# A change to a kernel

A Trainium2 kernel in raw Bass. Each change is traced through the code before it is run; then its result is given, and at the end why.

## The inputs

From the reference program:

~~~python
D_MODEL = 1024
BATCH = 1
SEQ = 512
DEPTH = 2
A_WIDTH = 512
A_GROUPS = 8
A_CHUNK = 128
B_HEADS = 8
B_NOPE = 64
B_ROPE = 32
B_VDIM = 64
B_QK = B_NOPE + B_ROPE
B_Q_LORA = 384
B_KV_LORA = 256
Q_BLOCK = 128
ROPE_BASE = 10000.0
C_HEADS = 8
C_DK = 64
C_DV = 64
C_CONV = 4
C_CHUNK = 64
C_QKV = C_HEADS * (2 * C_DK + C_DV)
C_Z = C_HEADS * C_DV
N_BRANCH = 3
BRANCH_WIDTH = 512
D_FF = 4 * D_MODEL
EPS = 1e-6
SPLIT_SIZES = (A_WIDTH, A_WIDTH, B_Q_LORA, B_KV_LORA, B_ROPE, C_QKV, C_Z, C_HEADS, C_HEADS, N_BRANCH * D_MODEL)
D_IN = 2 * A_WIDTH + B_Q_LORA + B_KV_LORA + B_ROPE + C_QKV + C_Z + 2 * C_HEADS + N_BRANCH * D_MODEL
kernel_name = "hybrid_gated_gmlp_mla_deltanet"
_drawn_inputs = setup_inputs
def setup_inputs(seed: int = 0) -> dict:
    key = jax.random.key(seed)
    ks = jax.random.split(key, 24)
    f32 = jnp.float32
    def nrm(k, shape, scale):
        return jax.random.normal(k, shape, f32) * scale
    def gain(k, shape):
        return 1.0 + 0.02 * jax.random.normal(k, shape, f32)
    x = jax.random.normal(ks[0], (BATCH, SEQ, D_MODEL), f32)
    offset = jax.random.randint(ks[1], (BATCH, 1), 0, 4096, dtype=jnp.int32)
    positions = offset + jnp.arange(SEQ, dtype=jnp.int32)[None, :]
    dt = jnp.exp(jax.random.uniform(ks[15], (DEPTH, C_HEADS), f32) * (jnp.log(0.1) - jnp.log(0.001)) + jnp.log(0.001))
    return {
        "x": x,
        "positions": positions,
        "norm1_g": gain(ks[2], (DEPTH, D_MODEL)),
        "w_in": nrm(ks[3], (DEPTH, D_MODEL, D_IN), D_MODEL ** -0.5),
        "sgu_norm_g": gain(ks[4], (DEPTH, A_WIDTH)),
        "w_spatial": nrm(ks[5], (DEPTH, A_GROUPS, A_CHUNK, A_CHUNK), A_CHUNK ** -0.5),
        "b_spatial": gain(ks[6], (DEPTH, A_GROUPS, A_CHUNK)),
        "q_lat_norm_g": gain(ks[7], (DEPTH, B_Q_LORA)),
        "w_q_up": nrm(ks[8], (DEPTH, B_Q_LORA, B_HEADS * B_QK), B_Q_LORA ** -0.5),
        "kv_lat_norm_g": gain(ks[9], (DEPTH, B_KV_LORA)),
        "w_kv_up": nrm(ks[10], (DEPTH, B_KV_LORA, B_HEADS * (B_NOPE + B_VDIM)), B_KV_LORA ** -0.5),
        "q_norm_g": gain(ks[11], (DEPTH, B_QK)),
        "k_norm_g": gain(ks[12], (DEPTH, B_QK)),
        "conv_w": nrm(ks[13], (DEPTH, C_CONV, C_QKV), C_CONV ** -0.5),
        "a_log": jnp.log(jax.random.uniform(ks[14], (DEPTH, C_HEADS), f32, 1.0, 16.0)),
        "dt_bias": dt + jnp.log(-jnp.expm1(-dt)),
        "o_norm_g": gain(ks[16], (DEPTH, C_DV)),
        "w_branch": nrm(ks[17], (DEPTH, N_BRANCH, BRANCH_WIDTH, D_MODEL), BRANCH_WIDTH ** -0.5),
        "w_out": nrm(ks[18], (DEPTH, D_MODEL, D_MODEL), D_MODEL ** -0.5),
        "norm2_g": gain(ks[19], (DEPTH, D_MODEL)),
        "w_ff1": nrm(ks[20], (DEPTH, D_MODEL, D_FF), D_MODEL ** -0.5),
        "w_ff2": nrm(ks[21], (DEPTH, D_FF, D_MODEL), D_FF ** -0.5),
    }
def setup_inputs(seed=0):
    import zlib
    import numpy as np
    out = dict(_drawn_inputs(seed))
    spreads = {}
    factors = {'norm1_g': 2.69,
     'sgu_norm_g': 8.0,
     'b_spatial': 6.48,
     'q_lat_norm_g': 8.0,
     'kv_lat_norm_g': 8.0,
     'q_norm_g': 8.0,
     'k_norm_g': 8.0,
     'o_norm_g': 6.561}
    for name, (base, spread) in spreads.items():
        noise = np.random.default_rng([zlib.crc32(name.encode()), seed]).standard_normal(out[name].shape)
        drawn = base * np.exp(spread * noise) if base else spread * noise
        out[name] = __import__('jax').numpy.asarray(drawn.astype(out[name].dtype))
    for name, factor in factors.items():
        out[name] = (out[name] * factor).astype(out[name].dtype)
    return out
~~~

## The kernel

This version passes the check below. Parts that the changes do not touch are left out, as marked.

~~~python
from contextlib import ExitStack
import numpy as np
import concourse.bass as bass
from concourse import mybir
F32 = mybir.dt.float32
F32R = mybir.dt.float32r
I32 = mybir.dt.int32
BF16 = mybir.dt.bfloat16
ALU = mybir.AluOpType
ACT = mybir.ActivationFunctionType
AX = mybir.AxisListType
P = 128
DEPTH = 2
SEQ = 512
D = 1024
TT = SEQ // P
KD = D // P
A_WIDTH, A_GROUPS = 512, 8
HEADS = 8
PAIRS = HEADS // 2
# ... lines 21 to 23 left out
CHUNK, CDIM = 64, 64
CHUNKS = SEQ // CHUNK
# ... lines 26 to 42 left out
def chains(step):
    return [(par, step - par) for par in range(2) if 0 <= step - par < CHUNKS]
TILES = (
    [("misc", 0)]
    + [("k", j) for j in range(4)] + [("q", j) for j in range(4)] + [("v", j) for j in range(4)]
    + [("lat", j) for j in range(5)] + [("z", j) for j in range(4)] + [("av", j) for j in range(3)]
    + [("gate2", d) for d in range(KD)] + [("av", 3)]
    + [("au", j) for j in range(4)] + [("gate1", d) for d in range(KD)]
    + [("gate0", d) for d in range(KD)]
)
TILE_NO = {t: n for n, t in enumerate(TILES)}
def unit_order():
    order = []
    for t in TILES:
        if t == ("av", 3):
            order += [("kvup", c) for c in range(2)]
        order.append(t)
        if t == ("av", 3):
# ... lines 61 to 69 left out
U = len(UNITS)
UCOLS = 1024
RAW, RING = 2, 4
FF0 = UNIT_NO[("ff1", 0)]
assert U % RING == 0 and FF0 % RING == 0
CST = {}
_at = 0
for _name, _n in (("ident", P), ("incl", P), ("ind", PAIRS * 8), ("block", P), ("ones", P), ("causal", P), ("tril", P),
                  ("freq", ROPE // 2), ("pair", PAIRS * P), ("sel", HEADS * P), ("strict", P), ("level", 6 * P), ("reset", SEQ)):
    CST[_name] = (_at, _at + _n)
    _at += _n
# ... lines 81 to 87 stand in the diff
                  ("qg", ROPE), ("kg", ROPE), ("qgt", 1), ("kgt", 1), ("alog", 1), ("dt", 1), ("bsp", P), ("wsp", A_GROUPS * P)):
    PRM[_name] = (_at, _at + _n)
    _at += _n
NPRM = _at
ROUND = 1.5 * 2.0 ** 23
TWO_PI = (6.28125, 8117 * 2.0 ** -22, 2 * np.pi - 6.28125 - 8117 * 2.0 ** -22)
ROPE_STEPS = 16
class Steps:
    def __init__(self):
        self.n = 0
    def next(self):
        self.n += 1
        return self.n
class PerLayer:
    unit_split = U; unit_done = U
    x_stored = 16; prm_loaded = 16; x_loaded = 16
    h_lo = 16; x_copied = 16; sq_ready = 16; acc_step = 14; stat_summed = 2; rl_done = 2; rstd_ready = 2
    act_tile = 12; csq_ready = 8; csq_summed = 8
    soft_abs = 1; soft_ln = 1; soft_done = 1; decay_rows = 1; g_turned = 1; g_token = 1; cum_done = 1; ln_done = 1; egl_done = 1
    weights_done = 1; rows_split = 1; a_turned = 1; c_turned = 1; b_turned = 1; a_rows = 1; c_rows = 1; bsplit_ready = 1; token_done = 1
    expo_done = 8; decay_done = 8; gram_done = 8; gated_done = 8; k_turned = 4; v_turned = 4; tok_scaled = 8
    qk_bcast = 8; qk_exp = 8; kqe_done = 8
    lanes_in = 1; lanes_zero = 1; lanes_set = 1; inv_step = 62; inv_placed = 3
    lower_done = 4; lower_copied = 4; corner_done = 4; corner_placed = 4
    state_zero = 1; ws_done = 8; r_ready = 8; tr_done = 9; vnew_done = 9; supd_done = 8; sdec_done = 7; state_done = 8; o_done = 9; o_copied = 9
    osq_ready = 4; osum_ready = 4; o_root = 4; oinv_ready = 4; on_done = 4; o_token_turned = 4
    z_scaled = 4; z_ready = 4; oval_ready = 4; bval_ready = 4; b_hi = 10; b_lo = 10
    gate_scaled = 24; y_read = 24; m_ready = 8; m_hi = 8; m_lo = 8
    lsq_ready = 5; lsq_step = 5; lln_done = 2; linv_ready = 2; lat_val = 5; lat_hi = 5; lat_lo = 5; kr_turned = 1; kr_copied = 1; kr_placed = 1
    up_done = 12; up_copied = 16; rope_tables = 1; qkss_ready = 2; qk_root = 2; qkr_ready = 2; qk_scaled = 1; rope_first = 3; rope_second = 3; rope_high = 3; qk_ready = 3; qk_turned = 8
    qk_copied_a = 6; qk_copied_v = 2
    score_done = 32; row_max = 32; max_done = 32; prob_done = 32; pT_done = 32; pT_copied = 32; pv_done = 16
    pinv_ready = 4; inv_spread = 4; inv_copied = 4; ob_ready = 4
    av_ready = 4; asq_ready = 4; asq_step = 4; ainv_ready = 1; au_ready = 4; av_scaled = 4; av_turned = 4; vtok_ready = 4
    wsp_masked = 1; wsp_turned = 2; wsp_copied = 2; sv_done = 4
    sums_full = 30; x_added = 40; relu_done = 32; f_hi = 32; f_lo = 32; fsq_step = 32
    bank_read = 27
def hybrid_trunk(nc, stream, params, x, positions, constants, out):
    with ExitStack() as ctx:
        def sb(name, shape, dt=F32):
            return ctx.enter_context(nc.sbuf_tensor(name, shape, dt))
        def sem(name):
            return ctx.enter_context(nc.semaphore(name))
        identb, causalb = sb("identb", [P, P], BF16), sb("causalb", [P, P], BF16)
        krope, trig = sb("krope", [P, TT, ROPE]), sb("trig", [P, 2, TT, ROPE // 2])
        sb("front", [P, (FRONT - 1536) // 4])
        hHi, hLo = sb("hHi", [P, KD, SEQ], F32R), sb("hLo", [P, KD, SEQ], F32R)
# ... lines 135 to 138 left out
        headr, pairr = sb("headr", [P, HEADS, P], F32R), sb("pairr", [P, 2, PAIRS, P], F32R)
# ... lines 140 to 143 left out
        eglb, expa = sb("eglb", [P, PAIRS, CHUNKS + 1]), sb("expa", [HEADS, 1])
# ... lines 145 to 150 left out
        sb("back", [P, BACK // 4])
        def at(kib, name, shape, dt=F32):
# ... lines 153 to 157 left out
        selin = at(32, "selin", [STACK, (PAIRS + HEADS) * P])
        xT, merged = at(0, "xT", [P, KD, SEQ]), at(16, "merged", [P, KD, SEQ])
# ... lines 160 to 164 left out
        kqT, vT = at(0, "kqT", [P, 2, PAIRS, SEQ]), at(16, "vT", [P, PAIRS, SEQ])
# ... lines 166 to 171 left out
        kqe = at(24, "kqe", [P, PAIRS, TT, 2, 2, CHUNK])
# ... lines 173 to 176 left out
        r, vnew = at(56, "r", [P, PAIRS, 64]), at(58, "vnew", [P, 2, PAIRS, 64])
        state, sdec = at(88, "state", [P, PAIRS, 64]), at(90, "sdec", [P, PAIRS, 64])
# ... lines 179 to 196 left out
        ps = ctx.enter_context(nc.psum_tensor("ps", [P, 8, 512], F32))
# ... lines 198 to 214 left out
        acc_step, stat_summed, rl_done, rstd_ready = sem("acc_step"), sem("stat_summed"), sem("rl_done"), sem("rstd_ready")
        act_tile, csq_ready, csq_summed = sem("act_tile"), sem("csq_ready"), sem("csq_summed")
        soft_abs, soft_ln, soft_done, cum_done = sem("soft_abs"), sem("soft_ln"), sem("soft_done"), sem("cum_done")
        decay_rows, g_turned, g_token, ln_done = sem("decay_rows"), sem("g_turned"), sem("g_token"), sem("ln_done")
        egl_done, weights_done, rows_split = sem("egl_done"), sem("weights_done"), sem("rows_split")
        a_turned, c_turned, b_turned = sem("a_turned"), sem("c_turned"), sem("b_turned")
        a_rows, c_rows, bsplit_ready, token_done = sem("a_rows"), sem("c_rows"), sem("bsplit_ready"), sem("token_done")
        expo_done, decay_done, gram_done, gated_done = sem("expo_done"), sem("decay_done"), sem("gram_done"), sem("gated_done")
        k_turned, v_turned, tok_scaled = sem("k_turned"), sem("v_turned"), sem("tok_scaled")
        qk_bcast, qk_exp, kqe_done = sem("qk_bcast"), sem("qk_exp"), sem("kqe_done")
        lanes_in, lanes_zero, lanes_set = sem("lanes_in"), sem("lanes_zero"), sem("lanes_set")
        inv_step, inv_placed = sem("inv_step"), sem("inv_placed")
        lower_done, lower_copied, corner_done = sem("lower_done"), sem("lower_copied"), sem("corner_done")
        corner_placed = sem("corner_placed")
        state_zero, ws_done, r_ready, tr_done = sem("state_zero"), sem("ws_done"), sem("r_ready"), sem("tr_done")
        vnew_done, supd_done, sdec_done, state_done = sem("vnew_done"), sem("supd_done"), sem("sdec_done"), sem("state_done")
        o_done, o_copied = sem("o_done"), sem("o_copied")
        osq_ready, osum_ready, o_root, oinv_ready = sem("osq_ready"), sem("osum_ready"), sem("o_root"), sem("oinv_ready")
        on_done, o_token_turned = sem("on_done"), sem("o_token_turned")
        z_scaled, gate_scaled = sem("z_scaled"), sem("gate_scaled")
        z_ready, oval_ready, bval_ready = sem("z_ready"), sem("oval_ready"), sem("bval_ready")
        b_hi, b_lo = sem("b_hi"), sem("b_lo")
        y_read, m_ready, m_hi, m_lo = sem("y_read"), sem("m_ready"), sem("m_hi"), sem("m_lo")
        lsq_ready, lsq_step, linv_ready, lat_val = sem("lsq_ready"), sem("lsq_step"), sem("linv_ready"), sem("lat_val")
        lln_done = sem("lln_done")
        lat_hi, lat_lo, kr_turned, kr_copied = sem("lat_hi"), sem("lat_lo"), sem("kr_turned"), sem("kr_copied")
        kr_placed = sem("kr_placed")
        rope_tables, qk_scaled, row_max_done = sem("rope_tables"), sem("qk_scaled"), sem("row_max_done")
        rope_first, rope_high, rope_second = sem("rope_first"), sem("rope_high"), sem("rope_second")
# ... lines 244 to 257 left out
        vector_step, scalar_step = sem("vector_step"), sem("scalar_step")
        bank_read = [sem(f"bank_read{bank}") for bank in range(2)]
        per = PerLayer
# ... lines 261 to 304 left out
        def _(pe):
            pe.wait_ge(ident_in, 16)
            for layer in range(DEPTH):
                mm = nc.tensor.matmul
                def S(n):
                    return ps[:, 2 + n]
                def passes(o, l, lc, r, rc, start, stop):
                    (lh, ll), (rh, rl) = l, r
                    mm(o, lh[lc], rh[rc], start=start, stop=False)
                    mm(o, lh[lc], rl[rc], start=False, stop=False)
                    return mm(o, ll[lc], rh[rc], start=False, stop=stop)
                def turn_x():
                    for d in range(KD):
# ... lines 318 to 326 left out
                def sum_stream(norm):
                    pe.wait_ge(acc_step, 7 * norm + 7)
                    pe.wait_ge(tables_in, 64)
                    mm(S(2), c("ones"), acc[:], start=True, stop=True).then_inc(stat_summed, 1)
# ... lines 331 to 357 left out
                def project(tile, steps=range(KD)):
                    n, u = TILE_NO[tile], UNIT_NO[tile]
                    if steps[0] == 0:
                        if n >= 2:
                            pe.wait_ge(bank_read[n % 2], layer * per.bank_read + n // 2)
                        pe.wait_ge(unit_split, layer * per.unit_split + u + 1)
                    slot = u % RING
                    for k in steps:
                        if n == 0:
                            pe.wait_ge(h_lo, layer * per.h_lo + k + 1)
                        last = passes(bank_of(n), (wHi, wLo), np.s_[:, slot, k * P:(k + 1) * P], (hHi, hLo), np.s_[:, k], k == 0, k == KD - 1)
                    if steps[-1] == KD - 1:
                        last.then_inc(unit_done, 1)
                def sum_squares(i):
                    pe.wait_ge(csq_ready, layer * per.csq_ready + i + 1)
                    for t in range(TT):
                        at = (i // 4 * TT + t) * HEADS + 2 * (i % 4)
                        last = mm(S(0)[:, at:at + 2], csq[:, i % 2, t * P:(t + 1) * P], c("ind", i % 4, 8)[:, 2 * (i % 4):2 * (i % 4) + 2],
# ... lines 376 to 383 left out
                def cumulate():
                    pe.wait_ge(g_token, layer * per.g_token + 1)
                    pe.wait_ge(tri_done, 1)
                    mm(S(2)[:, 0:32], tri[:], gtok[:, :, 0:HEADS], start=True, stop=True)
                    mm(S(2)[:, 32:64], c("block"), gtok[:, :, 0:HEADS], start=True, stop=True)
                    for par in range(2):
                        last = mm(S(1)[64 * par:64 * par + 64, 256:288], c("ones")[:, 0:64], gone[:, :, :, par::2], start=True, stop=True)
# ... lines 391 to 397 left out
                def exponents(tt, par):
                    m = 2 * tt + par
                    e = S(4 + par)
# ... lines 401 to 406 left out
                    mm(e, identr[:], inclr[:].unsqueeze(1).broadcast_to([P, 8, CHUNK]), start=True, stop=False)
                    mm(e, bsplit[:, tt * P:(tt + 1) * P], headr[:, par::2, 0:CHUNK].unsqueeze(2).broadcast_to([P, PAIRS, 2, CHUNK]),
                       start=False, stop=False)
                    for j in range(PAIRS):
                        last = mm(e[:, j * P:(j + 1) * P], headr[:, 2 * j + par], rowsr[:, tt], start=False, stop=j == 3)
                    last.then_inc(expo_done, 1)
                def gram(tt):
# ... lines 414 to 417 left out
                    for j in range(PAIRS):
                        for par in range(2):
                            half = np.s_[64 * par:64 * par + 64]
                            for ch in range(2):
                                ts = np.s_[tt * P + 64 * ch:tt * P + 64 * ch + 64]
                                last = mm(S(par)[64 * ch:64 * ch + 64, j * P:(j + 1) * P], kqT[half, 0, j, ts], kqT[half, :, j, ts],
                                          start=True, stop=True)
                    last.then_inc(gram_done, 2)
                def prep(tt):
# ... lines 427 to 434 left out
                    for j in range(PAIRS):
                        last = nc.tensor.transpose(S(pair)[:, j * P:(j + 1) * P], kqT[:, 0, j, ts], ident)
                    last.then_inc(k_turned, 1)
                    for j in range(PAIRS):
                        last = nc.tensor.transpose(S(pair + 1)[:, j * P:(j + 1) * P], vT[:, j, ts], ident)
                    last.then_inc(v_turned, 1)
                def spread_rows(n):
# ... lines 442 to 445 left out
                    mm(S(2 + n % 2), pairr[:, n % 2, n // 2], rowsr[:].rearrange("p t k s -> p (t k s)"), start=True, stop=True
# ... lines 447 to 457 left out
                def lower_products():
                    pe.wait_ge(inv_placed, layer * per.inv_placed + 1)
                    pe.wait_ge(linv_ready, layer * per.linv_ready + 2)
                    pe.wait_ge(kr_copied, layer * per.kr_copied + 1)
                    for hf in range(2):
                        for n in range(16):
                            g = 16 * hf + n
                            tt, h = divmod(g, HEADS)
                            for ch in range(2):
                                last = mm(S(2 + 2 * hf + ch)[64 * ch + 32:64 * ch + 64, 32 * n:32 * n + 32],
                                          gated[64 * ch:64 * ch + 32, tt, 0, h, 32:64], upper[64 * ch:64 * ch + 32, g], start=True, stop=True)
                        last.then_inc(lower_done, 2)
                        project(("z", 3), range(4 * hf, 4 * hf + 4))
# ... lines 471 to 476 stand in the diff
                            tt, h = divmod(g, HEADS)
                            for ch in range(2):
# ... lines 479 to 485 stand in the diff
                    cs = lambda par: np.s_[64 * par:64 * par + 64]
                    if step == 0:
# ... lines 488 to 507 stand in the diff
                            h = 2 * j + par
# ... lines 509 to 522 stand in the diff
                                    h = 2 * j + par
# ... lines 524 to 533 stand in the diff
                            hs = np.s_[64 * (m % 2):64 * (m % 2) + 64]
                            last = mm(S(step % 2)[hs, j * 64:j * 64 + 64], gated[hs, m // 2, 1, 2 * j + par], vnew[hs, step % 2, j],
                                      start=m == 0 and j == 0, stop=j == PAIRS - 1, skip_group_check=True)
                    last.then_inc(o_done, 1)
                def turn_delta_output(tt):
                    pe.wait_ge(on_done, layer * per.on_done + tt + 1)
                    if tt >= 2:
                        pe.wait_ge(oval_ready, layer * per.oval_ready + tt - 1)
                    for j in range(PAIRS):
                        last = nc.tensor.transpose(S(4 + tt % 2)[:, j * P:(j + 1) * P], o_tm[:, tt, j * P:(j + 1) * P], ident)
                    last.then_inc(o_token_turned, 1)
                def branch_out(br, first, beside=None):
                    for d2 in range(4):
                        if d2 == 0 and first == 0:
                            project((f"gate{br}", 0), range(0, 2))
                            turn_delta_output(2)
                            project((f"gate{br}", 0), range(2, 6))
                            turn_delta_output(3)
                            project((f"gate{br}", 0), range(6, KD))
                        else:
                            project((f"gate{br}", 2 * d2))
                        if d2 == 0 and first == 1:
                            sum_av()
                        project((f"gate{br}", 2 * d2 + 1))
# ... lines 558 to 572 left out
                if layer == 0:
                    turn_x()
                    for k in range(6):
                        project(("misc", 0), range(k, k + 1))
                        project(("k", 0), range(k, k + 1))
                    sum_stream(0)
                    project(("misc", 0), range(6, KD))
                    project(("k", 0), range(6, KD))
                else:
                    project(("misc", 0))
                    sum_stream(2 * layer)
                for i in range(12):
                    if i or layer:
                        project((("k", "q", "v")[i // 4], i % 4))
# ... lines 587 to 600 left out
                for j in range(5):
                    if j == 1:
                        project(("lat", 1), range(0, 2))
                        prep(0)
                        project(("lat", 1), range(2, KD))
                    else:
                        project(("lat", j))
                    if 1 <= j < 4:
                        prep(j)
                project(("z", 0))
# ... lines 611 to 614 left out
                for j in range(5):
                    pe.wait_ge(lsq_ready, layer * per.lsq_ready + j + 1)
                    last = mm(S(2 if j < 3 else 3), c("ones"), lsq[:, j % 2], start=j in (0, 3), stop=j in (2, 4))
                    last.then_inc(lsq_step, 1)
                project(("z", 1))
                project(("z", 2))
                lower_products()
                corner_products()
                for step in range(CHUNKS + 1):
                    recur(step)
                turn_delta_output(1)
                project(("av", 2))
# ... lines 627 to 670 left out
                project(("av", 3))
# ... lines 672 to 676 left out
                def scores(n):
# ... lines 678 to 682 left out
                    mm(bank[:, 0:w], qhT[0:QK, h, i * P:w], khT[0:QK, h, 0:w], start=True, stop=False)
                    mm(bank[:, i * P:w], identb[:], causalb[:], start=False, stop=True).then_inc(score_done, 1)
# ... lines 685 to 693 left out
                def weigh_pair(pair):
# ... lines 695 to 698 left out
                    for kb in range(i + 1):
                        for par in range(2):
                            h = 2 * j + par
                            last = mm(S(4 + i % 2)[64 * par:64 * par + 64, j * P:(j + 1) * P], vtm[:, kb, h * 64:h * 64 + 64],
                                      probT[:, (2 * pair + par) % 4, kb * P:(kb + 1) * P], start=kb == 0, stop=kb == i, skip_group_check=True)
                    last.then_inc(pv_done, 1)
                def spread_sums(i):
# ... lines 706 to 708 left out
                    for h in range(HEADS):
                        last = mm(output_bank(i)[64 * (h % 2):64 * (h % 2) + 64, h // 2 * P:(h // 2 + 1) * P],
                                  pinv[:, i % 2, h:h + 1].broadcast_to([P, 64]), ident, start=True, stop=True)
                    last.then_inc(inv_spread, 1)
                for n in range(32 + 2):
                    if n < 32:
# ... lines 715 to 717 left out
                        project(("au", n // 8), range(n % 8, n % 8 + 1))
# ... lines 719 to 725 left out
                def sum_av():
                    for j in range(4):
                        pe.wait_ge(asq_ready, layer * per.asq_ready + j + 1)
                        mm(S(0), c("ones"), asq[:, j % 2], start=j == 0, stop=j == 3).then_inc(asq_step, 1)
# ... lines 730 to 744 left out
                def mix_tokens(j):
# ... lines 746 to 749 left out
                    mm(o, pairr[:, 0, j], biasr[:].unsqueeze(1).broadcast_to([P, TT, P]), start=True, stop=False,
                       skip_group_check=True)
                    for t in range(TT):
                        for par in range(2):
                            g = 2 * j + par
                            last = mm(o[64 * par:64 * par + 64, t * P:(t + 1) * P], vtok[:, t, g * 64:g * 64 + 64], wspT[:, g],
                                      start=False, stop=t == 3, skip_group_check=True)
# ... lines 757 to 769 left out
                for q in range(4):
                    b = q % 2
                    for f in range(8):
# ... lines 773 to 778 left out
                        for k in range(KD):
                            if n == 0:
                                pe.wait_ge(h_lo, layer * per.h_lo + 8 + k + 1)
                            last = passes(bank_of(f), (wHi, wLo), np.s_[:, slot, k * P:(k + 1) * P], (hHi, hLo), np.s_[:, k], k == 0, k == KD - 1)
# ... lines 783 to 795 left out
                if layer == DEPTH - 1:
                    for d in range(4, KD):
                        turn_out(d)
        @block.scalar
        def _(act):
            act.dma_start(cst[:, 0:P], constants[:, 0:P]).then_inc(ident_in, 16)
            act.dma_start(prm[:, 0:PRM["bsp"][0]], params[0][:, 0:PRM["bsp"][0]]).then_inc(prm_loaded, 16)
            nc.scalar.preload_act_table(ACT.Ln)
            def stream_high(norm, ready, count):
# ... lines 805 to 810 left out
                for d in range(KD):
# ... lines 812 to 816 left out
                square(KD - 1)
# ... lines 818 to 830 left out
            for ch in range(2):
                rows = np.s_[64 * ch:64 * ch + STACK]
                nc.scalar.copy(pairr[rows, ch].rearrange("p j n -> p (j n)"), selin[:, 0:PAIRS * P])
                nc.scalar.copy(headr[rows, :, 64 * ch:64 * ch + 64], selin[:, PAIRS * P:].rearrange("p (h n) -> p h n", h=HEADS)[:, :, 0:64])
# ... lines 835 to 838 left out
            steps = Steps()
            for layer in range(DEPTH):
                f = nc.scalar.activation
                def S(n):
                    return ps[:, 2 + n]
                def inverse_root(o, i, scale):
                    f(o, i, ACT.Ln, bias=epsb[0:o.shape[0]], scale=scale).then_inc(scalar_step, 1)
                    act.wait_ge(scalar_step, steps.next())
                    return f(o, o, ACT.Exp, scale=-0.5)
                def branch_gates(br, first, after=None):
                    gate = sg if first else sg2
                    for d in range(KD):
# ... lines 851 to 885 left out
                for i in range(9):
                    if i == 1:
                        act.wait_ge(soft_abs, layer * per.soft_abs + 1)
                        f(arow[0:STACK], arow[0:STACK], ACT.Exp, scale=-1.0).then_inc(scalar_step, 1)
                        act.wait_ge(scalar_step, steps.next())
                        f(expa[:], p("alog", parts=HEADS), ACT.Exp)
                        f(arow[0:STACK], arow[0:STACK], ACT.Ln, bias=1.0).then_inc(soft_ln, 1)
                    if i == 8:
# ... lines 894 to 898 left out
                        for par in range(2):
                            rows = np.s_[64 * par:64 * par + 64]
                            ins = f(eglb[rows, :, par:par + CHUNKS].rearrange("p j (t c) -> p c t j", c=2),
# ... lines 902 to 954 left out
                for hf in range(2):
                    for ch in range(2):
                        act.wait_ge(lower_done, layer * per.lower_done + 2 * hf + ch + 1)
                        rows = np.s_[64 * ch + 32:64 * ch + 64]
                        f(lower[rows, 16 * hf:16 * hf + 16].rearrange("p n s -> p (n s)"), S(2 + 2 * hf + ch)[rows], ACT.Copy, scale=-1.0
                          ).then_inc(lower_copied, 1)
                    if hf == 0:
                        take_z(2)
                for hf in range(2):
                    for ch in range(2):
                        rows = np.s_[64 * ch:64 * ch + 32]
                        act.wait_ge(corner_done, layer * per.corner_done + 2 * hf + ch + 1)
                        nc.scalar.copy(gated[rows, 2 * hf:2 * hf + 2, 0, :, 32:64],
                                       S((4 + 2 * hf + ch) % 6)[rows].rearrange("p (t h s) -> p t h s", t=2, h=HEADS)).then_inc(corner_placed, 1)
                        if hf == 0 and ch == 0:
                            take_z(3)
                def square_o(tt):
                    act.wait_ge(o_copied, layer * per.o_copied + 2 * tt + 3)
                    if tt >= 2:
                        act.wait_ge(osum_ready, layer * per.osum_ready + tt - 1)
                    f(osq[:, tt % 2], o_tm[:, tt], ACT.Square).then_inc(osq_ready, 1)
                def root_o(tt):
                    act.wait_ge(osum_ready, layer * per.osum_ready + tt + 1)
                    f(ostat[:, tt], ostat[:, tt], ACT.Sqrt, bias=epsb[:], scale=1.0 / VDIM).then_inc(o_root, 1)
                def copy_output(step):
                    act.wait_ge(o_done, layer * per.o_done + step + 1)
                    for par, m in chains(step):
                        rows = np.s_[64 * (m % 2):64 * (m % 2) + 64]
                        ins = nc.scalar.copy(o_tm[rows, m // 2].rearrange("p (j q v) -> p j q v", j=PAIRS, q=2)[:, :, par],
                                             S(step % 2)[rows, 0:256].rearrange("p (j v) -> p j v", j=PAIRS))
# ... lines 985 to 1000 stand in the diff
                nc.scalar.copy(bHi[early], oval[early]).then_inc(b_hi, 1)
                act.wait_ge(oval_ready, layer * per.oval_ready + 4)
                nc.scalar.copy(bHi[final], oval[final]).then_inc(b_hi, 1)
                def latent_high(j):
                    if j < 5:
                        act.wait_ge(lat_val, layer * per.lat_val + j + 1)
                        nc.scalar.copy(latHi[:, j], ltmp[:, j % 2]).then_inc(lat_hi, 1)
                branch_gates(2, 0, latent_high)
                def heads_scale(n, order):
                    act.wait_ge(qkss_ready, layer * per.qkss_ready + order + 1)
                    f(headstat[:, n], headstat[:, n], ACT.Sqrt, bias=epsb[:] if n else epsqk[:], scale=1.0 / QK if n else 1.0).then_inc(qk_root, 1)
                act.wait_ge(y_read, layer * per.y_read + 8)
                nc.scalar.preload_act_table(ACT.Sqrt)
# ... lines 1014 to 1044 left out
                nc.scalar.preload_act_table(ACT.Exp)
# ... lines 1046 to 1074 left out
                for j in range(4):
                    tile = TILE_NO[("av", j)]
# ... lines 1077 to 1117 left out
                else:
                    for d in range(KD):
# ... lines 1120 to 1129 left out
        def _(dve):
            turns, steps = Steps(), Steps()
# ... lines 1132 to 1144 left out
            def stream_low(norm, full, done):
# ... lines 1146 to 1156 left out
                for d in range(KD):
# ... lines 1158 to 1164 left out
                low(KD - 1)
                accumulate(KD - 2)
                accumulate(KD - 1)
            def zero_rows():
# ... lines 1169 to 1171 left out
                nc.vector.memset(gone[:], 0.0).then_inc(vector_step, 1)
                dve.wait_ge(vector_step, steps.next())
            def rotation_angles(n):
                if n == 0:
                    dve.wait_ge(tables_in, 64)
                    nc.vector.tensor_copy(posf[:], posi[:]).then_inc(rope_step, 1)
                    dve.wait_ge(rope_step, turns.next())
# ... lines 1179 to 1182 left out
                dve.wait_ge(rope_step, turns.next())
                nc.vector.tensor_scalar(cyc, ang[n], float(1 / (2 * np.pi)), 0.25 * n, ALU.mult, ALU.add).then_inc(rope_step, 1)
                dve.wait_ge(rope_step, turns.next())
                nc.vector.tensor_scalar(cyc, cyc, ROUND, -ROUND, ALU.add, ALU.add).then_inc(rope_step, 1)
                dve.wait_ge(rope_step, turns.next())
                for part in TWO_PI:
                    nc.vector.scalar_tensor_tensor(ang[n], cyc, -part, ang[n], ALU.mult, ALU.add).then_inc(rope_step, 1)
                    dve.wait_ge(rope_step, turns.next())
                if n:
                    nc.vector.tensor_scalar(ang[n], ang[n], float(np.pi / 2), None, ALU.add).then_inc(rope_step, 1)
                    dve.wait_ge(rope_step, turns.next())
                nc.vector.tensor_scalar(trig[:, n], ang[n], 3.1415925, -3.1415925, ALU.min, ALU.max).then_inc(rope_step, 1)
                dve.wait_ge(rope_step, turns.next())
# ... lines 1196 to 1200 left out
            for layer in range(DEPTH):
                tt_, ts_, stt = nc.vector.tensor_tensor, nc.vector.tensor_scalar, nc.vector.scalar_tensor_tensor
                def S(n):
                    return ps[:, 2 + n]
# ... lines 1205 to 1209 left out
                def branch_merge(br, first, after=None, finished=None):
                    gate = sg if first else sg2
                    for d in range(KD):
# ... lines 1213 to 1240 left out
                stt(xrow[0:STACK], b0[0:STACK], sgn[:], rstdT[0:STACK], ALU.mult, ALU.mult).then_inc(vector_step, 1)
                rows = np.s_[MISC_ROPE:MISC_ROPE + ROPE]
                tt_(krT[:], b0[rows], rstdT[rows], ALU.mult).then_inc(bank_read[TILE_NO[("misc", 0)] % 2], 1)
                dve.wait_ge(vector_step, steps.next())
                ts_(xrow[0:HEADS], xrow[0:HEADS], p("dt", parts=HEADS), None, ALU.add).then_inc(vector_step, 1)
                dve.wait_ge(vector_step, steps.next())
                def conv(i):
# ... lines 1248 to 1250 left out
                    scaled(src, (name, j)).then_inc(vector_step, 1)
                    dve.wait_ge(vector_step, steps.next())
                    if i >= 2:
                        dve.wait_ge(act_tile, layer * per.act_tile + i - 1)
                    ts_(dst, src, p("conv", w0 + 3), None, ALU.mult).then_inc(vector_step, 1)
                    dve.wait_ge(vector_step, steps.next())
                    for back in range(1, CONV):
                        ins = stt(dst[:, back:], src[:, 0:SEQ - back], p("conv", w0 + 3 - back), dst[:, back:], ALU.mult, ALU.add)
                        if back < CONV - 1:
                            ins.then_inc(vector_step, 1)
                            dve.wait_ge(vector_step, steps.next())
# ... lines 1262 to 1265 left out
                def gate_chunk(tt):
                    split_kinds = lambda t: t.rearrange("p (j k s) -> p k j s", j=PAIRS, k=2)
                    dve.wait_ge(gram_done, layer * per.gram_done + 2 * tt + 2)
                    for par in range(2):
                        dve.wait_ge(decay_done, layer * per.decay_done + 2 * tt + par + 1)
                        tt_(gated[:, tt, :, par::2], split_kinds(S(par)), split_kinds(decay[:, par]), ALU.mult).then_inc(gated_done, 1)
                    for m in (2 * tt, 2 * tt + 1):
                        scale_pair(m)
                def scale_pair(m):
                    ch, j = m % 2, m // 2
                    dve.wait_ge(qk_exp, layer * per.qk_exp + m + 1)
                    tt_(kqe[:, j, :, ch].transpose([0, 2, 1, 3]), kqT[:, :, j].rearrange("p k (t c s) -> p k t c s", t=TT, c=2)[:, :, :, ch],
# ... lines 1278 to 1302 left out
                stt(abc[:, 0], lnkq[:, 0], -0.5, gsum, ALU.mult, ALU.add).then_inc(vector_step, 1)
                dve.wait_ge(vector_step, steps.next())
                tt_(late[:], abc[:, 2], glast, ALU.add).then_inc(weights_done, 1)
                tt_(abc[:, 0], abc[:, 0], gtok[:, :, LOW:STACK], ALU.add).then_inc(vector_step, 1)
                dve.wait_ge(vector_step, steps.next())
                nc.vector.tensor_copy(absplit[:, :, :, 0:HEADS], abc[:]).then_inc(vector_step, 1)
                dve.wait_ge(vector_step, steps.next())
# ... lines 1310 to 1332 left out
                def scale_z(j):
                    scaled(bank_of(TILE_NO[("z", j)]), ("z", j)).then_inc(z_scaled, 1)
# ... lines 1335 to 1350 left out
                for k in range(31):
# ... lines 1352 to 1364 left out
                        token_rows(3)
                        take_lat(4)
                    if k == 22:
                        scale_z(0)
                for g in (0, 2):
                    rows = np.s_[32 * g:32 * g + 32]
                    ins = nc.vector.transpose(upper[rows].transpose([0, 2, 1]), xt[rows])
                ins.then_inc(inv_placed, 1)
                scale_z(1)
                for g in (1, 3, 0, 2):
                    rows = np.s_[32 * g:32 * g + 32]
# ... lines 1376 to 1382 stand in the diff
                def sum_o(tt):
                    dve.wait_ge(osq_ready, layer * per.osq_ready + tt + 1)
                    nc.vector.reduce_sum(ostat[:, tt], by_head(osq[:, tt % 2]), AX.X).then_inc(osum_ready, 1)
                def scale_o(tt):
                    dve.wait_ge(o_root, layer * per.o_root + tt + 1)
                    nc.vector.reciprocal(ostat[:, tt], ostat[:, tt]).then_inc(oinv_ready, 1)
                    dve.wait_ge(oinv_ready, layer * per.oinv_ready + tt + 1)
                    tt_(by_head(o_tm[:, tt]), by_head(o_tm[:, tt]), ostat[:, tt].unsqueeze(2).broadcast_to([P, HEADS, 64]), ALU.mult).then_inc(on_done, 1)
                def gate_o(tt):
                    dve.wait_ge(o_token_turned, layer * per.o_token_turned + tt + 1)
                    ts = np.s_[:, :, tt * P:(tt + 1) * P]
                    stt(oval[ts], S(4 + tt % 2).rearrange("p (j n) -> p j n", j=PAIRS), p("onorm", 0), szz[ts], ALU.mult, ALU.mult).then_inc(oval_ready, 1)
                def split_o(part, done):
                    dve.wait_ge(b_hi, layer * per.b_hi + done)
                    tt_(bLo[part], oval[part], bHi[part].bitcast(F32), ALU.subtract).then_inc(b_lo, 1)
                dve.wait_ge(z_ready, layer * per.z_ready + 4)
                dve.wait_ge(state_zero, layer * per.state_zero + 1)
                by_pair = lambda t: t.rearrange("p (j v) -> p j v", j=PAIRS)
                for step in range(CHUNKS + 1):
                    if step:
                        dve.wait_ge(ws_done, layer * per.ws_done + step)
                        for par, m in chains(step):
                            if m:
                                hs = np.s_[64 * (m % 2):64 * (m % 2) + 64]
                                ins = tt_(r[hs], rhsv[hs, m // 2].rearrange("p (j q v) -> p j q v", j=PAIRS, q=2)[:, :, par],
                                          by_pair(S(2)[hs, 0:256]), ALU.subtract)
                        ins.then_inc(r_ready, 1)
# ... lines 1410 to 1417 stand in the diff
                        gate_o(0)
                    else:
                        dve.wait_ge(supd_done, layer * per.supd_done + step + 1)
                        if step:
                            rows = np.s_[64:128] if step == CHUNKS - 1 else np.s_[0:128]
                            dve.wait_ge(sdec_done, layer * per.sdec_done + step)
                            tt_(state[rows], sdec[rows], by_pair(S(3)[rows, 0:256]), ALU.add).then_inc(state_done, 1)
                        else:
                            nc.vector.tensor_copy(state[0:64], by_pair(S(3)[0:64, 0:256])).then_inc(state_done, 1)
                take(avT[:, 1], ("av", 1))
                scale_o(2)
                gate_o(1)
                sum_o(3)
                take(avT[:, 2], ("av", 2))
# ... lines 1432 to 1482 left out
                tt_(square, krope[:], krope[:], ALU.mult).then_inc(vector_step, 1)
                dve.wait_ge(vector_step, steps.next())
                nc.vector.reduce_sum(krsum[:], square, AX.X).then_inc(vector_step, 1)
# ... lines 1486 to 1488 left out
                ins.then_inc(vector_step, 1)
                steps.next()
                dve.wait_ge(vector_step, steps.next())
# ... lines 1492 to 1501 left out
                take(avT[:, 3], ("av", 3))
# ... lines 1503 to 1564 left out
                nc.vector.memset(biasr[:].bitcast(F32), 0.0).then_inc(vector_step, 1)
                dve.wait_ge(vector_step, steps.next())
                nc.vector.tensor_copy(biasr[0:HEADS], p("bsp", parts=HEADS)).then_inc(vector_step, 1)
                dve.wait_ge(vector_step, steps.next())
# ... lines 1569 to 1590 left out
                for q in range(4):
# ... lines 1592 to 1610 left out
                    else:
                        for d in range(KD):
                            sums_ready(d, full, done)
                            tt_(xT[:, d], xT[:, d], sums_bank(d), ALU.add).then_inc(x_added, 1)
def shape_constants():
# ... lines 1616 to 1620 left out
    same = (i // CHUNK) == (m // CHUNK)
# ... lines 1622 to 1629 left out
    j = np.arange(PAIRS)[None, :, None]
# ... lines 1631 to 1641 left out
def lay_out_weights(w_in, w_q_up, w_kv_up, w_branch, w_out, w_ff1, w_ff2):
    stream = np.zeros((DEPTH * U, P, UCOLS), np.float32)
    at_col = {"q": C_Q, "k": C_K, "v": C_V, "z": C_Z, "lat": Q_LAT, "av": A_V, "au": A_U}
    def tiles(w, k0, nk, c0, n):
        return w[k0 * P:(k0 + nk) * P, c0:c0 + n].reshape(nk, P, n).transpose(1, 0, 2)
    for l in range(DEPTH):
        for u, (kind, i) in enumerate(UNITS):
            dst = stream[l * U + u]
            if kind == "misc":
                v = dst.reshape(P, KD, P)
                v[:, :, MISC_ROPE:MISC_ROPE + ROPE] = tiles(w_in[l], 0, KD, K_ROPE, ROPE)
                v[:, :, MISC_B:MISC_B + HEADS] = tiles(w_in[l], 0, KD, C_B, HEADS)
                v[:, :, MISC_A:MISC_A + HEADS] = tiles(w_in[l], 0, KD, C_A, HEADS)
                continue
            if kind in at_col:
                t = tiles(w_in[l], 0, KD, at_col[kind] + i * P, P)
            elif kind.startswith("gate"):
                t = tiles(w_in[l], 0, KD, GATES + int(kind[4]) * D + i * P, P)
# ... lines 1660 to 1667 left out
            elif kind == "ff1":
                t = tiles(w_ff1[l], 0, KD, i * P, P)
# ... lines 1670 to 1681 left out
        columns = lambda v: v.reshape(-1, P).T
# ... lines 1683 to 1717 left out
~~~

## The check

Each version is built for the chip and then run in the instruction-level simulator with its race detector on. The run must end, and the outputs must be finite and agree with the reference within bounds. A version can fail by a data race, a semaphore race, a deadlock, NaN or inf, wrong values, a read of memory that it has not written, or a refusal by the build. The simulator fills memory that was never written with NaN and refuses most reads of bytes that still belong to an earlier tile. The race detector takes semaphore waits and drains, with what follows from them, as order. Queue order serves between TensorE's matmuls and transposes, except in the row-tile case below; on another engine it does not order a compute instruction's write after an earlier compute instruction's read, whatever the distance. It also counts as data races, when nothing orders them, two engines on one PSUM bank and 32-partition quadrant, reads included; two matmuls from different row tiles of one tiling mode into one bank and quadrant; and two Pool instructions in which different Q7 cores both read or both write the same 16 partitions, the cores being counted from each operand's start partition. A wait on an engine's compute instruction covers its earlier compute instructions. Most reads of SBUF or PSUM bytes last written under another tensor's name are refused, padding included.

## Change 1, to the kernel above

~~~diff
--- before.py
+++ after.py
@@ -81,7 +81,7 @@
 NCST = _at
 NCST_F32 = CST["pair"][0]
 LOW, STACK = 32, 32 + HEADS
-FRONT, BACK = 1920, 320
+FRONT, BACK = 1920, 304
 PRM = {}
 _at = 0
 for _name, _n in (("g1", KD), ("g2", KD), ("sgu", 4), ("qlat", 3), ("kvlat", 2), ("onorm", 1), ("conv", 12 * CONV),
@@ -471,6 +471,7 @@
                 def corner_products():
                     pe.wait_ge(inv_placed, layer * per.inv_placed + 3)
                     pe.wait_ge(lower_copied, layer * per.lower_copied + 4)
+                    project(("av", 0), range(0, 4))
                     for hf in range(2):
                         for n in range(16):
                             g = 16 * hf + n
@@ -479,7 +480,8 @@
                                 last = mm(S((4 + 2 * hf + ch) % 6)[64 * ch:64 * ch + 32, 32 * n:32 * n + 32],
                                           lower[64 * ch + 32:64 * ch + 64, g], gated[64 * ch + 32:64 * ch + 64, tt, 0, h, 32:64], start=True, stop=True)
                         last.then_inc(corner_done, 2)
-                        project(("av", 0), range(4 * hf, 4 * hf + 4))
+                        if hf == 0:
+                            project(("av", 0), range(4, KD))
                 def recur(step):
                     both = chains(step)
                     hs = lambda m: np.s_[64 * (m % 2):64 * (m % 2) + 64]
@@ -488,20 +490,15 @@
                         pe.wait_ge(corner_placed, layer * per.corner_placed + 2)
                     else:
                         pe.wait_ge(state_done, layer * per.state_done + step)
-                        if step == 1:
-                            pe.wait_ge(corner_placed, layer * per.corner_placed + 4)
-                        else:
-                            pe.wait_ge(o_copied, layer * per.o_copied + step - 1)
                         for j in range(PAIRS):
                             for par, m in both:
                                 if m:
                                     last = mm(S(2)[hs(m), j * 64:j * 64 + 64], kqe[cs(par), j, m // 2, m % 2, 0], state[cs(par), j], start=True, stop=True)
                         last.then_inc(ws_done, 1)
-                        for j in range(PAIRS):
-                            for par, m in both:
-                                if m:
-                                    mm(S(step % 2)[hs(m), j * 64:j * 64 + 64], kqe[cs(par), j, m // 2, m % 2, 1], state[cs(par), j],
-                                       start=j == 0, stop=False, skip_group_check=True)
+                        if step < CHUNKS:
+                            project(("av", 1), range(step, step + 1))
+                        else:
+                            turn_delta_output(0)
                         pe.wait_ge(r_ready, layer * per.r_ready + step)
                     for j in range(PAIRS):
                         for par, m in both:
@@ -509,14 +506,19 @@
                             last = mm(S(2)[hs(m), 256 + j * 64:256 + j * 64 + 64], gated[hs(m), m // 2, 0, h],
                                       r[hs(m), j] if m else rhsv[hs(m), 0, h * 64:h * 64 + 64], start=True, stop=True)
                     last.then_inc(tr_done, 1)
-                    if step:
-                        chunk_output(step - 1)
-                    else:
+                    if step == 0:
                         project(("av", 1), range(0, 1))
+                    if step == 1:
+                        pe.wait_ge(corner_placed, layer * per.corner_placed + 4)
+                    if step >= 2:
+                        pe.wait_ge(o_copied, layer * per.o_copied + step - 1)
+                    for j in range(PAIRS):
+                        for par, m in both:
+                            if m:
+                                mm(S(step % 2)[hs(m), j * 64:j * 64 + 64], kqe[cs(par), j, m // 2, m % 2, 1], state[cs(par), j],
+                                   start=j == 0, stop=False, skip_group_check=True)
                     pe.wait_ge(vnew_done, layer * per.vnew_done + step + 1)
-                    if step == CHUNKS:
-                        chunk_output(step)
-                    else:
+                    if step < CHUNKS:
                         for j in range(PAIRS):
                             for par, m in both:
                                 if m < CHUNKS - 1:
@@ -524,10 +526,9 @@
                                     last = mm(S(3)[cs(par), j * 64:j * 64 + 64], kend[hs(m), m // 2, h * 64:h * 64 + 64], vnew[hs(m), step % 2, j],
                                               start=True, stop=True)
                         last.then_inc(supd_done, 1)
-                        if step < CHUNKS - 1:
-                            project(("av", 1), range(step + 1, step + 2))
-                        else:
-                            turn_delta_output(0)
+                    if step == 0:
+                        pe.wait_ge(corner_placed, layer * per.corner_placed + 4)
+                    chunk_output(step)
                 def chunk_output(step):
                     for j in range(PAIRS):
                         for par, m in chains(step):
@@ -985,16 +986,14 @@
                     ins.then_inc(o_copied, 1)
                     if step and step % 2 == 0:
                         square_o(step // 2 - 1)
+                nc.scalar.preload_act_table(ACT.Sqrt)
                 for step in range(CHUNKS + 1):
                     rows = np.s_[0:64] if step == 0 else np.s_[64:128] if step == CHUNKS else np.s_[0:128]
                     act.wait_ge(tr_done, layer * per.tr_done + step + 1)
                     nc.scalar.copy(vnew[rows, step % 2].rearrange("p j v -> p (j v)"), S(2)[rows, 256:512]).then_inc(vnew_done, 1)
-                    if step in (5, 7):
-                        root_o((step - 5) // 2)
-                    if step:
-                        copy_output(step - 1)
-                root_o(2)
-                copy_output(CHUNKS)
+                    if step in (4, 6, 8):
+                        root_o((step - 4) // 2)
+                    copy_output(step)
                 root_o(3)
                 early, final = np.s_[:, :, 0:3 * P], np.s_[:, :, 3 * P:]
                 act.wait_ge(oval_ready, layer * per.oval_ready + 3)
@@ -1376,7 +1375,8 @@
                     ins = nc.vector.transpose(heads_of(g, 0).rearrange("p t h s -> p s t h"), xt[rows].transpose([0, 2, 1]))
                     if g % 2 == 0:
                         ins.then_inc(inv_placed, 1)
-                scale_z(2)
+                    if g == 3:
+                        scale_z(2)
                 scale_z(3)
                 nc.vector.memset(state[64:128], 0.0).then_inc(state_zero, 1)
                 take(avT[:, 0], ("av", 0))
@@ -1410,8 +1410,8 @@
                     if 0 < step < CHUNKS:
                         dve.wait_ge(state_done, layer * per.state_done + step)
                         tt_(sdec[:], state[:], eglb[:, :, step:step + 1].broadcast_to([P, PAIRS, 64]), ALU.mult).then_inc(sdec_done, 1)
-                    if step in (4, 6, 8):
-                        sum_o((step - 4) // 2)
+                    if step in (3, 5, 7):
+                        sum_o((step - 3) // 2)
                     if step in (6, 8):
                         scale_o((step - 6) // 2)
                     if step == CHUNKS:
~~~

### Trace

1. Hunks in order.
- `BACK` 320 to 304: padding tensor `back`, 80 to 76 floats per partition.
- `corner_products`: `project(("av",0), range(0,4))` moves before the corner matmuls; k=4..7 follow hf 0.
- `recur`: waits on `corner_placed`+4 and `o_copied`, and the q·state matmuls into S(step%2), move after `tr_done`; `project(("av",1))` and `turn_delta_output(0)` move before `r_ready`; `chunk_output(step)` runs in its own step.
- ScalarE: new Sqrt preload; `root_o` at steps 4, 6, 8; `copy_output(step)` in its own step.
- VectorE: `scale_z(2)` moves inside the transpose loop at g==3; `sum_o` at steps 3, 5, 7.

2. `BACK`. The tensor shrinks by 16 bytes, and 304//4 = 76 is whole. How `at()` forms addresses is left out. No printed line reads `back`.

3. av0 projection. `TILE_NO`: misc 0, k 1-4, q 5-8, v 9-12, lat 13-17, z 18-21, av0 22, av1 23. av0 at k=0 waits `bank_read[0] >= 11`, meaning tile 20 (z2) has been read. Is that read behind `corner_done`? VectorE `scale_z(2)` sits in the transpose loop with no printed wait on corner results; the body of `scaled` is left out. ScalarE `take_z(2)` stands after hf 0 of the `lower` copies, before any `corner_done` wait. Either reader precedes the corner stage, so no cycle forms. `unit_done` order stays z3, av0, av1.

4. `scale_z(2)` at g==3. It needs z2 projected: `project(("z",2))` precedes `lower_products` on TensorE. `inv_placed`+2 and +3 (g=0, g=2) now come after it; the wait for +3 in `corner_products` is later than z2. `inv_placed` still totals 3 and `z_scaled` 4 in order 0..3. It touches bank 0, while its neighbours transpose other data (`xt` in PSUM banks 2 and 3, `gated` in SBUF), so they share no bytes.

5. Counts per layer. `ws_done`: steps 1..8 = 8. `tr_done` 9. `supd_done`: steps 0..7 = 8. `o_done`: `chunk_output(0..8)` = 9. `o_copied` 9. `square_o` at copies 2, 4, 6, 8 = 4. `root_o`: 0, 1, 2 in loop plus 3 = 4. av1: k=0 at step 0, k=1..7 at steps 1..7. All agree with `PerLayer`.

6. Banks S(0), S(1) against corner copies. hf 1 writes `S((6+ch)%6)` = S(0), S(1), read by ScalarE as `corner_placed` 3 and 4. `chunk_output(0)` writes S(0) and reads `gated[..., 0, 1, ...]`; it follows the new `if step == 0: pe.wait_ge(corner_placed, +4)`. Step 1's S(1) write repeats that wait. ScalarE issues all four copies before its step loop, so the wait can be met. The inverse read `gated[hs(m), m//2, 0, h]` for tt 2, 3 comes after this wait too.

7. Reuse of S(step%2). Step 2 writes S(0) after `o_copied >= 1`, the copy of step 0; step 8 after `o_copied >= 7`, the copy of step 6. `copy_output(s)` waits `o_done >= s+1`, raised by the last matmul of `chunk_output(s)`. ScalarE reads S(s%2) while TensorE works on S(2), S(3) and the other parity: different banks.

8. Accumulation in S(step%2). `chains(1)` = [(0,1),(1,0)]: q·state for m=1 into rows 64:128, start at j=0; `chunk_output(1)` adds m=1 without start and opens m=0 on rows 0:64 with `start=m == 0 and j == 0`. Step 4: m=4 rows 0:64, m=3 rows 64:128, each started at j=0. Step 8: m=7 only. The Trainium skill, PSUM page, states that the first matmul clears the bits of its bank on the quadrants it writes, and warns that a second start in the same bank and quadrant spoils an open group. Between the q·state matmuls and `chunk_output` only supd matmuls into S(3) are issued, so the bits hold.

9. Row tiles in one bank and quadrant. q·state reads partitions `cs(par)`, `chunk_output` reads `hs(m)`, both writing rows `hs(m)`. At step 2, m=2, par 0: both 0:64; m=1, par 1: both 64:128. At step 1, m=1, par 0: 0:64 against 64:128, different row tiles into the same quadrants of S(1). Is there an order? TensorE issues tr (increments `tr_done`), then q·state, then waits `vnew_done >= step+1`. That wait follows from ScalarE's wait on `tr_done`, which covers tr and earlier instructions, not q·state, now issued after tr. At step 0 av1 is projected, but for step 1 nothing else intervenes except supd matmuls, which carry no wait. In the old order q·state preceded tr of its own step, and `chunk_output(step)` came after `vnew_done`, so `tr_done` covered it. Now no wait between q·state of step 1 and `chunk_output(1)` follows from q·state's completion.

10. Same tiling mode? q·state: `kqe[cs(par), j, tt, c, 1]` is 64 partitions by 64 columns, `state[cs(par), j]` 64 by 64, output 64 partitions. `chunk_output`: `gated[hs, tt, 1, h]` 64 by 64, `vnew[hs, ., j]` 64 by 64. Both are 64×64 tiles; column tile at 64, row tiles 0 and 64. The Trainium skill, PSUM page, states that different row tiles must not reach one bank at once and that software must synchronise them. The supd matmuls lie between in the queue, yet the check does not accept queue order between different row tiles of one tiling mode in one bank and quadrant. Step 1, m=1, bank `ps[:, 3]`, quadrants 2 and 3: unordered pair. Steps 3, 5, 7 repeat it for both chains; step 8 matches (par 1, m=7, both 64:128).

11. S(2) and S(3) for comparison. ws (rows `cs(par)`) then tr (rows `hs(m)`) are split by `r_ready`, which follows `ws_done`. tr then next ws: `vnew_done` follows `tr_done`. supd to next supd: `state_done` follows `supd_done`. Each has a covering wait.

12. SBUF hazards. `state` is read by q·state(s) and overwritten after `supd_done >= s+1`, raised by a later matmul in the queue; closed. `vnew[s%2]` is overwritten after `tr_done >= s+1`, later than `chunk_output(s-2)`. `r` is overwritten after `ws_done`, later than tr(s-1).

13. Cycles in the norm chain. `sum_o(0)` at VectorE step 3 needs `square_o(0)` after `copy_output(2)`, needing TensorE step 2 only. `root_o(0)` at ScalarE step 4 needs `sum_o(0)`. `scale_o(0)` at VectorE step 6; `turn_delta_output(0)` at step 8 waits `on_done >= 1`, met. `scale_o(1)` at step 8 needs `root_o(1)` from step 6. `square_o(2)` at copy 6 waits `osum_ready >= 1`; `square_o(3)` waits 2, from step 5. `sum_o(2)` at VectorE step 7 needs copy 6, which needs TensorE step 6, and that needs `state_done >= 6`, from step 5. The chain runs forward throughout. `turn_delta_output(0)` into S(4) follows `corner_placed`+4.

14. Sqrt preload. It stands between PSUM copies; the Trainium skill, ScalarE page, lists copy as present in every set, and it has no memory operand.

15. Weighing. Counts, waits and values hold. The one fault is steps 9-10: two 64×64 matmuls from row tiles 0 and 64 into S(1), quadrants 2-3, at step 1 of layer 0, with no covering wait on any schedule. The forecast is a data race; a pass would need the detector to credit the intervening supd matmuls, which the check's wording does not grant.

Verdict before the run: it fails with a data race (chance of passing: 17 in 100).

### Result

The version failed with a data race.

~~~text
PsumBankConflict: PSUM bank conflict (core 0): PE WRITE(ps) and the earlier PE WRITE(ps) both use PSUM bank 3, partitions 64-95, and nothing orders them: the earlier instruction is PE instruction #960 and engine PE is only synchronized with PE instructions through #956. PSUM collision: two Tensor Engine matmuls from different row tiles (stationary operands at SBUF partitions 0 and 64, tiling mode 64x64) write the same PSUM bank quadrant (partitions 64-127 and 64-127) without ordering. The PE array runs different row tiles of one tiling mode concurrently; on trn2 this is NRT error 1004 (PSUM_COLLISION) at 4 or more fp32 columns per matmul and silently wrong sums at 1-2 columns.
Prior Instruction I-1245 :  PE Matmult out=[dt.float32@ps_set+263872:[[4096, 64], [1, 64]]] in=[dt.float32@state_set+192:[[256, 64], [1, 64]], dt.float32@kqe_set+3264:[[4096, 64], [1, 64]]] start_tensor_calc=False stop_tensor_calc=False tile_size=(64, 64) tile_position=(0, 64) 
Current Instruction I-1255 :  PE Matmult out=[dt.float32@ps_set+263680:[[4096, 64], [1, 64]]] in=[dt.float32@vnew_set+33024:[[512, 64], [1, 64]], dt.float32@gated_set+262656:[[4096, 64], [1, 64]]] start_tensor_calc=False stop_tensor_calc=False tile_size=(64, 64) tile_position=(64, 64) 
~~~

## Trying a fix

Steps 9 and 10 found this: I-1245, prior #960, is a q·state matmul in row tile 0; I-1255 is `chunk_output(1)` in row tile 64. Synchronization stops at #956. An odd-step wait on `supd_done`, raised after q·state, supplies the order.

~~~diff
--- before.py
+++ after.py
@@ -527,4 +527,6 @@
                                               start=True, stop=True)
                         last.then_inc(supd_done, 1)
+                        if step % 2:
+                            pe.wait_ge(supd_done, layer * per.supd_done + step + 1)
                     if step == 0:
                         pe.wait_ge(corner_placed, layer * per.corner_placed + 4)
~~~

The supd matmul follows q·state on TensorE, so waiting for its increment covers q·state before `chunk_output` at steps 1, 3, 5 and 7. Even steps and step 8 keep equal row tiles. Counts stay at 8; the awaited matmul is already queued and later increments follow the wait, so no deadlock arises. The remaining risk is a later fault, perhaps in left-out lines, that the first race hid. Chance of passing: 87 in 100.

The patched version passed the check.

The run confirms that the wait at steps 1, 3, 5 and 7 orders the pairs that differ in row tile; the patched version was not run on a chip. It cures the fault and keeps the change. On odd steps the wait also holds `chunk_output` until the `S(3)` matmuls finish, an order that the fault does not call for. An increment on the last q·state matmul, on a semaphore of its own and waited for at the same place, would order the pair without it.

## Why change 1 failed

Step 10 gives the rule: different row tiles of one tiling mode may not access one bank and quadrant at the same time, and software must synchronise them.

Before the change q·state stood before tr, and `chunk_output(step)` of steps 1 to 7 ran a step later, that of step 8 in its own step, behind a `vnew_done` wait that covered q·state.

On a chip an overlap of these 64-column writes raises error 1004; whether the intervening `S(3)` matmuls keep them apart in time is not run.

The trace in hindsight. Steps 9 and 10 decided it and hold: the supd matmuls between the pair increment `supd_done`, but in the failing version TensorE waits on nothing that follows from it before `chunk_output(1)`. The patched version adds that wait.

The result settles step 15's doubt: the detector does not credit the intervening supd matmuls by their place in the queue. Step 10's repeat at steps 3, 5, 7 agrees with `chains`; the message names one pair, of step 1. Steps 2 and 3 rested on left-out lines (`at()`, `scaled`); the patched version keeps both edits and passed.

To carry over. When a matmul, or a wait or increment beside it, moves in the TensorE queue, compare the start partitions of the operands of every matmul writing that bank and quadrant. Where two differ in row tile within one tiling mode, check that a wait or an explicit drain between them covers the completion of the earlier one; for the wait, an increment on a later TensorE matmul serves, as here.
